# A change to a kernel

A Trainium2 kernel in raw Bass. Each change is traced through the code before it is run; then its result is given, and at the end why.

## The inputs

From the reference program:

~~~python
D_MODEL = 1024
BATCH = 1
SEQ = 512
DEPTH = 2
DEC_BATCH = 8
DEC_SEQ = 1
PAST_LEN = 1024
PAGE_SIZE = 128
N_MIXERS = 2
N_GLA_LAYERS = (DEPTH + 1) // 2
N_NSA_LAYERS = DEPTH // 2
D_FF = 4 * D_MODEL
EPS = 1e-6
GLA_HEADS = 4
GLA_DK_TOT = D_MODEL // 2
GLA_DV_TOT = D_MODEL
GLA_DK = GLA_DK_TOT // GLA_HEADS
GLA_DV = GLA_DV_TOT // GLA_HEADS
GLA_GATE_RANK = 16
GLA_TAU = 16.0
GLA_CHUNK = 64
GLA_IN = 2 * GLA_DK_TOT + 2 * GLA_DV_TOT + GLA_GATE_RANK
NSA_HEADS = 16
NSA_KV_HEADS = 4
NSA_GROUP = NSA_HEADS // NSA_KV_HEADS
HEAD_DIM = D_MODEL // NSA_HEADS
NSA_QD = NSA_HEADS * HEAD_DIM
NSA_KVD = NSA_KV_HEADS * HEAD_DIM
NSA_IN = NSA_QD + 6 * NSA_KVD + 3 * NSA_HEADS
L_CMP = 32
CMP_STRIDE = 16
CMP_HIDDEN = 4 * HEAD_DIM
L_SLC = 64
SLC_RATIO = L_SLC // CMP_STRIDE
N_SEL = 16
WINDOW = 512
NSA_QBLOCK = 64
ROT_DIM = HEAD_DIM // 4
ROPE_THETA = 500000.0
kernel_name = 'gla_nsa_hybrid_step'
~~~

The reference program's inputs, by name, type and shape:

~~~text
x_prompt: float32 [1, 512, 1024]
x_sample: float32 [8, 1, 1024]
state_gla: float32 [1, 8, 4, 128, 256]
cache_k_cmp: float32 [1, 80, 128, 4, 64]
cache_v_cmp: float32 [1, 80, 128, 4, 64]
cache_k_slc: float32 [1, 80, 128, 4, 64]
cache_v_slc: float32 [1, 80, 128, 4, 64]
cache_k_win: float32 [1, 8, 512, 4, 64]
cache_v_win: float32 [1, 8, 512, 4, 64]
page_table: int32 [8, 8]
norm_mix: float32 [2, 1024]
norm_mlp: float32 [2, 1024]
mlp_up: float32 [2, 1024, 4096]
mlp_down: float32 [2, 4096, 1024]
gla_w_in: float32 [1, 1024, 3088]
gla_w_gate2: float32 [1, 16, 512]
gla_b_gate: float32 [1, 512]
gla_g_out: float32 [1, 256]
gla_w_out: float32 [1, 1024, 1024]
nsa_w_in: float32 [1, 1024, 2608]
nsa_b_gate: float32 [1, 48]
nsa_g_q: float32 [1, 64]
nsa_g_k: float32 [1, 3, 64]
nsa_g_kcmp: float32 [1, 64]
nsa_cmp_pe: float32 [1, 2, 32, 64]
nsa_cmp_w1: float32 [1, 2, 32, 64, 256]
nsa_cmp_b1: float32 [1, 2, 256]
nsa_cmp_w2: float32 [1, 2, 256, 64]
nsa_w_out: float32 [1, 1024, 1024]
~~~

## The kernel

This version passes the check below. Parts that the changes do not touch are left out, as marked.

~~~python
import numpy as np
import concourse.bass as bass
from concourse import mybir
from contextlib import ExitStack
F32 = mybir.dt.float32
F32R = mybir.dt.float32r
BF16 = mybir.dt.bfloat16
I32 = mybir.dt.int32
ALU = mybir.AluOpType
ACT = mybir.ActivationFunctionType
AX = mybir.AxisListType
D = 1024
NP = 512
NS = 8
T = NP + NS
HT = T // 2
DC = D // 128
FF = 4 * D
FC = FF // 128
TT = NP // 128
EPS = 1e-6
NEG = -1e30
GH, DK, DV = 4, 128, 256
# ... lines 24 to 28 left out
KV, GQ = 4, 4
# ... lines 30 to 32 left out
CS = 16
# ... lines 34 to 38 left out
HH = PAST // CS
# ... lines 40 to 42 left out
PST = 5
LAG = 3
ROPED = {0, 1, 4, 5, 8, 9}
KOFF = [TT * SUB * (s * (s + 1) // 2) for s in range(NSUB + 1)]
# ... lines 47 to 50 left out
def _constant_columns():
    at = 0
# ... lines 53 to 60 left out
def _parameter_columns():
    at = 0
# ... lines 63 to 68 left out
def trunk(nc, ins, outs):
    ctx = ExitStack()
    with ctx:
# ... lines 72 to 80 left out
        at = {}
# ... lines 82 to 85 left out
        def carve(name, n):
            at[name] = (used[0], n)
            used[0] += n
            assert used[0] <= TOTAL, (name, used[0])
            return columns_of(used[0] - n, n)
        def cols(name, start, n):
            return columns_of(at[name][0] + start, n)
# ... lines 93 to 97 left out
        rstd = carve("rstd", T)
        rstd2 = carve("rstd2", T)
        eps_col = carve("eps_col", 1)
        identb = carve("identb", 64).bitcast(BF16)
        zerosb = carve("zerosb", 256).bitcast(BF16)
        used[0] = phase
        def C(name):
            a, n = CONSTS[name]
            return const[:, a:a + n]
        def P(name):
            a, n = PARAMS[name]
            return param[:, a:a + n]
        def part(name, start, *shape):
            return nc.alloc_sbuf_tensor_at(name, [128, *shape], F32R, offset=mem_base + 4 * start)
# ... lines 112 to 125 left out
        gq = carve("gq", GH * T).rearrange("p (h t) -> p h t", t=T)
        gk = carve("gk", GH * T).rearrange("p (h t) -> p h t", t=T)
        cum = carve("cum", GH * T).rearrange("p (h t) -> p h t", t=T)
        gr = carve("gr", DC * T).rearrange("p (c t) -> p c t", t=T)
        gv = carve("gv", 5 * D).rearrange("p (t n) -> p t n", n=D)
        assert used[0] == phase + 15520
        go = carve("go", DC * T).rearrange("p (c t) -> p c t", t=T)
        qe2 = carve("qe", 2 * NP).rearrange("p (s t) -> p s t", s=2)
        qp2 = carve("qp", 2 * NP).rearrange("p (s t) -> p s t", s=2)
        kd2 = carve("kd", 2 * NP).rearrange("p (s t) -> p s t", s=2)
        kp2 = carve("kp", 2 * KOFF[-1]).rearrange("p (s t) -> p s t", s=2)
# ... lines 137 to 153 stand in the diff
        sT = cols("hT", 0, 2 * D).rearrange("p (s c v) -> p s c v", s=2, c=TT)
        kdt2 = cols("hT", 2 * D, 2 * NP).rearrange("p (s c k) -> p s c k", s=2, c=TT)
        at2 = cols("hT", 3 * D, 2 * NP).rearrange("p (s c i) -> p s c i", s=2, c=TT)
        xin = cols("gr", 0, 4096).rearrange("p (t n) -> p t n", n=D)
        xins = cols("gv", 0, D)[0:NS, :]
        yout = cols("gq", 0, 4 * D).rearrange("p (t n) -> p t n", n=D)
        youts = cols("gv", 0, D)[0:NS, :]
# ... lines 161 to 186 left out
        nr2 = W(8 * T, 2 * T).rearrange("p (s t) -> p s t", s=2)
# ... lines 188 to 191 left out
        st2 = W(10 * T, 1024).rearrange("p (s n) -> p s n", s=2)
# ... lines 193 to 238 left out
        slot = [ctx.enter_context(nc.psum_tensor(f"slot{s}", [128, 2, 512], F32)) for s in range(4)]
        OUT_BANK, CMP_BANK = 4, 5
        slot += [slot[3][:, 0:1, :], slot[3][:, 1:2, :]]
        def sem(name):
            return ctx.enter_context(nc.semaphore(name))
# ... lines 244 to 250 left out
        gla_small_in = sem("gla_small_in")
        root_ready = sem("root_ready")
        bf_ready = sem("bf_ready")
# ... lines 254 to 262 left out
        heads_high_ready, ow_high_ready = sem("heads_high_ready"), sem("ow_high_ready")
# ... lines 264 to 272 left out
        gz_ready = sem("gz_ready")
        gv_ready = sem("gv_ready")
# ... lines 275 to 286 left out
        go_ready = sem("go_ready")
        s0_in = [sem(f"s0_in{g}") for g in range(2)]
        s0_scaled = sem("s0_scaled")
        s0_new = sem("s0_new")
        s0_out = [sem(f"s0_out{g}") for g in range(2)]
        od_full = sem("od_full")
        ogd_ready = sem("ogd_ready")
        qe_ready = sem("qe_ready")
        osq_ready = sem("osq_ready")
        on_ready = sem("on_ready")
# ... lines 297 to 363 left out
        def product(name, s):
            assert name not in turn
            turn[name] = (s, count[s])
            count[s] += 1
# ... lines 368 to 380 left out
        for c in range(GH):
            product(("gk", c), c % 2)
        for n in range(20):
            product(("gv", n), n % 2)
        for n in range(DC):
            product(("gr", n), n % 2)
# ... lines 387 to 398 stand in the diff
            product(("ms", 2 * layer + 1), 2)
            looped(("ff", layer), BLOCKS, [0, 1, 2, 3], PANELS)
# ... lines 401 to 417 left out
        for what, n in steps():
# ... lines 419 to 437 left out
        for what, r, sp in compression_steps():
# ... lines 439 to 474 left out
        for what, n in attention_steps():
# ... lines 476 to 505 left out
        def claim(eng, name, i=None, n=0):
            s, k = where(name, i, n)
            if not isinstance(k, int) or k > 0:
                eng.wait_ge(free[s], k)
            return slot[s], full[s]
        def await_product(eng, name, i=None, n=0):
            s, k = where(name, i, n)
            eng.wait_ge(full[s], k + 1)
            return slot[s], free[s]
# ... lines 515 to 539 left out
        def _(sp):
            assert CONSTS["ident"] == (0, 128)
            sp.dma_start(const[:, 0:128], ins["const"][:, 0:128]).then_inc(ident_in, 16)
            sp.dma_start(xins, ins["x_sample"].rearrange("b o n -> b (o n)")).then_inc(ident_in, 16)
# ... lines 544 to 547 left out
            sp.dma_start(param, ins["param"]).then_inc(consts_in, 16)
            sp.dma_start(const[:, 128:N_CONST], ins["const"][:, 128:N_CONST]).then_inc(consts_in, 16)
            def load_tile(t, s, k=None):
                k = t // 2 if k is None else k
                if not isinstance(k, int) or k > 0:
                    sp.wait_ge(tile_used[s], k)
                sp.dma_start(ring[:, s, :, :].rearrange("p c n -> p (c n)"),
                             ins["wt"][bass.ds(t, 1), :, :].rearrange("o p n -> p (o n)")
# ... lines 556 to 562 stand in the diff
                load_tile(t, t % 2)
            for g in range(2):
                sp.wait_ge(tile_used[g], TILE_GLA_OUT // 2)
# ... lines 566 to 571 stand in the diff
            def load_tiles(first, n):
                with sp.Fori(0, n // 2) as i:
                    for j in range(2):
# ... lines 575 to 577 left out
            for t in range(TILE_NSA_IN, TILE_NSA_OUT):
                load_tile(t, t % 2)
                if t == TILE_NSA_IN + 1:
                    sp.wait_ge(x_ready, X_FF0)
                    sp.dma_start(wgate.rearrange("p c n -> p (c n)"), ins["wgate"]).then_inc(nsa_small_in, 16)
                    sp.dma_start(w2.rearrange("p k c n -> p (k c n)"), ins["w2"]).then_inc(nsa_small_in, 16)
                    sp.dma_start(pages, ins["pages"]).then_inc(pages_in, 16)
                for i in {TILE_NSA_OUT - 2: range(3), TILE_NSA_OUT - 1: range(3, KINDS)}.get(t, ()):
                    sp.wait_ge(kvt_ready, 2 * i + 2)
                    for o, src in ((4 + 2 * i, kvt[:, 0:TT, 256 * i:256 * i + 256]),
                                   (5 + 2 * i, kvt[0:NS, TT, 256 * i:256 * i + 256])):
                        if o % 2 == 0:
                            dst = outs[o].rearrange("l o (t p) k d -> p (l o t) (k d)", p=128)
                        else:
                            dst = outs[o].rearrange("l b o k d -> (l b) (o k d)")
                        sp.dma_start(dst, src).then_inc(cmp_out if o in (4, 6) else kv_out, 16)
# ... lines 594 to 607 left out
            def win_load(cache, g, rows, s):
                sp.dma_start(rows, ins[cache][2 * g:2 * g + 2, :].rearrange("b (n f) -> (b n) f", n=HH)).then_inc(s, 16)
# ... lines 610 to 625 left out
        def _(pool):
            chain = [0]
            def link(ins_):
                chain[0] += 1
                ins_.then_inc(pool_chain, 1)
# ... lines 631 to 636 stand in the diff
                for s in range(NSUB):
                    w = SUB * (s + 1)
                    part = kp2[:, h % 2, KOFF[s]:KOFF[s + 1]].rearrange("p (c j) -> p c j", c=TT)
                    keys = gk[:, h, 0:NP].rearrange("p (c j) -> p c j", c=TT)[:, :, 0:w]
                    last = nc.gpsimd.tensor_tensor(part, part, keys, ALU.mult)
                last.then_inc(kp_ready, 1)
            def gla_weights_rest(n):
# ... lines 644 to 646 left out
                nc.gpsimd.tensor_tensor(gw_rest2[:, t % 2, :, columns], ring[:, t % 2, :, columns], high.bitcast(F32),
                                        ALU.subtract).then_inc(gw_rest_ready, 1)
            pool.wait_ge(wgr_high_ready, 1)
            nc.gpsimd.tensor_tensor(wgr_part[1][:, :, :], wgr, wgr_part[0][:, :, :].bitcast(F32), ALU.subtract)\
                .then_inc(wgr_rest_ready, 1)
            gla_weights_rest(0)
            for c in range(DC // 2):
                pool.wait_ge(mixed_high_ready, c + 1)
                nc.gpsimd.tensor_tensor(gh_part[1][:, c, :], hT[:, c, :], gh_part[0][:, c, :].bitcast(F32),
                                        ALU.subtract).then_inc(mixed_rest_ready[0], 1)
            for n in range(1, 6 * 4):
                gla_weights_rest(n)
                if n in (13, 15):
                    decay_keys((n - 13) // 2)
            def out_weights_rest(n):
                s, columns = (TILE_GLA_OUT + n // 4) % 2, slice(128 * (n % 4), 128 * (n % 4) + 128)
                pool.wait_ge(ow_high_ready, n + 1)
                nc.gpsimd.tensor_tensor(gw_rest2[:, s, :, columns], ring[:, s, :, columns],
                                        go_high_w[n % 4][:, :, :].bitcast(F32), ALU.subtract).then_inc(ow_rest_ready, 1)
            def out_rest(h):
                pool.wait_ge(heads_high_ready, h + 1)
# ... lines 668 to 670 left out
            for what, n in GLA_STEPS:
# ... lines 672 to 677 left out
                elif what == "nr" and n < 3:
                    pool.wait_ge(on_ready, n + 1)
                    o2, r2 = go[:, 2 * n:2 * n + 2, 0:NP], gr[:, 2 * n:2 * n + 2, 0:NP]
                    nc.gpsimd.tensor_tensor(o2, o2, r2, ALU.mult).then_inc(og_ready, 1)
                    if n == 2:
# ... lines 683 to 692 stand in the diff
                out_weights_rest(n)
            def gather(dst, cache, g, s):
                pool.indirect_dma_start(out=dst, out_offset=None, in_=ins[cache],
# ... lines 696 to 703 left out
            def projection_rest(n):
                pool.wait_ge(pw_high_ready, n + 1)
                if n == len(chunks):
                    nc.gpsimd.tensor_tensor(pw_part[0][1][:, :, 0:48], wgate, pw_part[0][0][:, :, 0:48].bitcast(F32),
                                            ALU.subtract).then_inc(pw_rest_ready, 1)
                    return
                t = TILE_NSA_IN + n // 4
                nc.gpsimd.tensor_tensor(pw_part[n % 2][1][:, :, :], ring[:, t % 2, :, 128 * (n % 4):128 * (n % 4) + 128],
                                        pw_part[n % 2][0][:, :, :].bitcast(F32), ALU.subtract).then_inc(pw_rest_ready, 1)
# ... lines 713 to 735 left out
            for r in range(10):
                nr = 128 if r % 5 < 4 else NP // CS
                pool.wait_ge(rows_in[r % 2], 16 * (r // 2 + 1))
                rows = rows16[r % 2][0:nr, :].rearrange("p (s k d) -> p k s d", s=CS, k=KV)
# ... lines 740 to 758 left out
            def scale_rows(n):
                w = 128 * (unit(n)[1] + 1)
                pool.wait_ge(weight_ready, n + 1)
                for a in range(2):
                    rows = pst[:, n % PST, a, 0:w]
# ... lines 764 to 777 left out
            for m in range(8):
# ... lines 779 to 799 left out
                rows = slc_keys if m < 4 else slc_values
# ... lines 801 to 807 left out
            pool.dma_start(outs[0].rearrange("o (t p) n -> p (o t) n", p=128), yout).then_inc(y_out, 16)
            pool.dma_start(outs[1].rearrange("b o n -> b (o n)"), youts).then_inc(y_out, 16)
            pool.wait_ge(y_out, 32)
            for g in range(2):
                pool.wait_ge(s0_out[g], 16)
# ... lines 813 to 816 left out
        def _(act):
            chain = [0]
            def link(ins_):
                chain[0] += 1
                ins_.then_inc(act_chain, 1)
                act.wait_ge(act_chain, chain[0])
            roots = [0]
            def root(out, name):
                ps, fr = await_product(act, name)
                nc.scalar.activation(halves(out), tok(ps), ACT.Sqrt, bias=eps_col).then_inc(root_ready, 1)
                roots[0] += 1
                act.wait_ge(root_ready, roots[0])
                act.sem_inc(fr, 1)
            def square(x_before, n, c):
                act.wait_ge(x_ready, x_before + c + 1)
# ... lines 832 to 838 stand in the diff
            nc.scalar.activation(wgr_part[0][:, :, :], wgr, ACT.Copy).then_inc(wgr_high_ready, 1)
            def gla_weights_high(n):
                t, columns, high = gla_weights(n)
                if n % 4 == 0:
                    act.wait_ge(tile_in[t % 2], 16 * (t // 2 + 1))
                nc.scalar.activation(high if t < 4 else high[:, :, :], ring[:, t % 2, :, columns], ACT.Copy)\
# ... lines 845 to 849 left out
            for c in range(DC):
                act.wait_ge(h_ready, c + 1)
                nc.scalar.activation(gh_part[0][:, c, :], hT[:, c, :], ACT.Copy).then_inc(mixed_high_ready, 1)
            ps, fr = await_product(act, "grank")
            nc.scalar.activation(halves(grank), ps[0:RANK, :, 0:HT], ACT.Copy).then_inc(grank_ready, 1)
            act.wait_ge(grank_ready, 1)
            act.sem_inc(fr, 1)
            for n in range(GH):
                ps, fr = await_product(act, ("gq", n))
                nc.scalar.activation(halves(gq[:, n, :]), tok(ps), ACT.Copy, scale=DK ** -0.5).then_inc(gz_ready, 1)
                act.wait_ge(gz_ready, n + 1)
# ... lines 861 to 863 left out
            for h in range(GH):
                ps, fr = await_product(act, ("gate", h))
                nc.scalar.activation(halves(cum[:, h, :]), tok(ps), ACT.Identity,
                                     bias=P("gla_b")[:, h:h + 1]).then_inc(gate_lin, 1)
                act.wait_ge(gate_lin, h + 1)
                act.sem_inc(fr, 1)
            for n in range(GH):
                ps, fr = await_product(act, ("gk", n))
                nc.scalar.activation(halves(gk[:, n, :]), tok(ps), ACT.Copy).then_inc(gz_ready, 1)
                act.wait_ge(gz_ready, GH + n + 1)
                act.sem_inc(fr, 1)
                gla_weights_high(8 + n)
            def exps_key(h):
# ... lines 877 to 879 left out
                nc.scalar.activation(kp2[:, h % 2, :], kp2[:, h % 2, :], ACT.Exp, scale=1 / TAU).then_inc(dif_exp, 1)
            def exps_query(h):
# ... lines 882 to 886 left out
                nc.scalar.activation(qe2[:, h % 2, :], cum[:, h, 0:NP], ACT.Exp, scale=1 / TAU)
                last_of = cum[:, h, 0:NP].rearrange("p (c j) -> p c j", c=TT)[:, :, 127]
                nc.scalar.activation(elast[:, h % 2, :], last_of, ACT.Exp, scale=1 / TAU).then_inc(qe_exp, 1)
            for n in range(20):
                if n == 0:
                    act.wait_ge(x_in[1], 16)
# ... lines 893 to 899 stand in the diff
                for block in {4: (12, 13), 9: (14, 15), 14: (16, 17)}.get(n, ()):
                    gla_weights_high(block)
                if n == 0:
                    link(nc.scalar.activation(logs, cum, ACT.Abs))
                elif n == 1:
                    link(nc.scalar.activation(logs, logs, ACT.Exp, scale=-1.0))
                elif n == 2:
                    nc.scalar.activation(logs, logs, ACT.Ln, bias=1.0).then_inc(gate_log, 1)
                elif n in (7, 11):
# ... lines 909 to 914 stand in the diff
                act.sem_inc(fr, 1)
                if n + 2 < DC:
                    gla_weights_high(18 + n)
            def out_weights_high(n):
                nc.scalar.activation(go_high_w[n % 4][:, :, :], ring[:, (TILE_GLA_OUT + n // 4) % 2, :,
                                                                    128 * (n % 4):128 * (n % 4) + 128],
                                     ACT.Copy).then_inc(ow_high_ready, 1)
# ... lines 922 to 927 stand in the diff
                    if h >= 2:
                        act.wait_ge(full[0], where(("u", h - 2))[1] + 1)
                    nc.scalar.activation(kdt2[:, h % 2, :, :], ps[:, 0, :].rearrange("p (c k) -> p c k", c=TT),
                                         ACT.Copy).then_inc(kt_ready, 1)
# ... lines 932 to 935 left out
                elif what == "xq":
                    exps_query(h)
# ... lines 938 to 945 stand in the diff
                    ps, fr = await_product(act, ("om", h))
                    if h >= 2:
                        act.wait_ge(on_ready, h - 1)
                    nc.scalar.activation((rstd2 if h % 2 else rstd)[:, 0:NP], ps[:, 0, :], ACT.Sqrt,
                                         bias=eps_col).then_inc(root_ready, 1)
                    roots[0] += 1
                    act.wait_ge(root_ready, roots[0])
# ... lines 953 to 959 left out
                elif what == "vb":
                    if h % 4 == 0:
                        act.wait_ge(s0_in[h // 4], 16)
                    for k in range(GH):
                        nc.scalar.activation(s0[:, h, k, :], s0[:, h, k, :], ACT.Copy,
                                             scale=edec[:, k, h:h + 1]).then_inc(s0_scaled, 1)
# ... lines 966 to 985 stand in the diff
            def projection_high(n):
                if n == len(chunks):
                    act.wait_ge(nsa_small_in, 32)
                    nc.scalar.activation(pw_part[0][0][:, :, 0:48], wgate, ACT.Copy).then_inc(pw_high_ready, 1)
# ... lines 990 to 993 left out
                nc.scalar.activation(pw_part[n % 2][0][:, :, :], ring[:, t % 2, :, 128 * (n % 4):128 * (n % 4) + 128],
                                     ACT.Copy).then_inc(pw_high_ready, 1)
            def nsa_out_weights_high(n):
                nc.scalar.activation(no_high_w[n % 4][:, :, :], ring[:, (TILE_NSA_OUT + n // 4) % 2, :,
                                                                    128 * (n % 4):128 * (n % 4) + 128],
                                     ACT.Copy).then_inc(ow_high_ready, 1)
            def feed_forward(layer, x_before):
                base = TILE_FF1 if layer else TILE_FF0
                def weights_high(i, k):
# ... lines 1003 to 1005 left out
                    nc.scalar.activation(w_part[k % 4][0][:, :, :], ring[:, s, :, 128 * (k % 4):128 * (k % 4) + 128],
                                         ACT.Copy).then_inc(w_high_ready, 1)
# ... lines 1008 to 1087 left out
            for what, r, sp in compression_steps():
# ... lines 1089 to 1104 left out
                elif what == "g":
# ... lines 1106 to 1109 left out
                    for c in range(2):
                        h2 = hid[:, c, :, :].rearrange("p m n -> p (m n)")[:, 0:rows_turned]
                        src = ps[:, c, 0:rows_turned] if g < 4 else ps[:, 1, 128 * c:128 * c + 128]
                        ins_ = nc.scalar.activation(h2, src, ACT.Gelu_apprx_tanh,
                                                    bias=hid_bias[:, 2 * kv + c:2 * kv + c + 1])
# ... lines 1115 to 1244 left out
        def _(dve):
            chain = [0]
            def link(ins_):
                chain[0] += 1
                ins_.then_inc(dve_chain, 1)
                dve.wait_ge(dve_chain, chain[0])
            roots = [0]
            def reciprocal_root(out):
                roots[0] += 1
                dve.wait_ge(root_ready, roots[0])
                link(nc.vector.reciprocal(out, out))
# ... lines 1256 to 1278 left out
            nc.vector.tensor_copy(identb, C("ident")).then_inc(bf_ready, 1)
# ... lines 1280 to 1300 left out
            def decay_exponents(h):
# ... lines 1302 to 1313 left out
                for s in range(NSUB):
                    w = SUB * (s + 1)
                    ref = SUB * s + SUB // 2 - 1
                    part = kp2[:, h % 2, KOFF[s]:KOFF[s + 1]].rearrange("p (c j) -> p c j", c=TT)
# ... lines 1318 to 1329 left out
            def causal(h):
                ps, fr = await_product(dve, ("at", h))
# ... lines 1332 to 1350 left out
                dve.wait_ge(st_ready, h + 1)
                dve.sem_inc(fr, 1)
            for h in range(2):
# ... lines 1354 to 1359 stand in the diff
                elif what == "db":
                    decay_keys(n)
                elif what == "dq":
                    decay_queries(n)
                elif what == "at":
# ... lines 1365 to 1367 left out
                elif what == "vb":
                    ps, fr = await_product(dve, ("vb", n))
                    vb = ps.rearrange("p a (h v) -> p (a h) v", h=2)
                    for h in range(GH):
                        dve.wait_ge(s0_scaled, GH * n + h + 1)
                        nc.vector.scalar_tensor_tensor(s0[:, n, h, :], vb[:, h, :], gk[:, h, NP + n:NP + n + 1],
                                                       s0[:, n, h, :], ALU.mult, ALU.add).then_inc(s0_new, 1)
                    dve.wait_ge(s0_new, GH * (n + 1))
                    dve.sem_inc(fr, 1)
                elif what == "nr":
                    scale = (rstd2 if n % 2 else rstd)[:, 0:NP]
                    reciprocal_root(scale)
                    for v in range(2):
# ... lines 1381 to 1397 stand in the diff
            dve.wait_ge(heads_high_ready, 5)
            nc.vector.tensor_tensor(go_part[1][:, 2 * GH - 2:2 * GH, 0:NP], o_last,
                                    go_part[0][:, 2 * GH - 2:2 * GH, 0:NP].bitcast(F32), ALU.subtract)\
                .then_inc(go_rest_ready["last_head"], 1)
            def add_to_x(name, before, layer):
                for c in range(DC):
# ... lines 1404 to 1408 left out
                    nc.vector.tensor_scalar(gx2[:, c % 2, :], xT[:, c, :],
                                            P("norm")[:, DC * (2 * layer + 1) + c:DC * (2 * layer + 1) + c + 1],
                                            None, ALU.mult).then_inc(gx_ready, 1)
                    add_squares(2 * layer + 1, c)
                    dve.wait_ge(h_high_ready, DC * layer + c + 1)
                    nc.vector.tensor_tensor(h_part[1][:, c, :], gx2[:, c % 2, :], h_part[0][:, c, :].bitcast(F32),
                                            ALU.subtract).then_inc(h_rest_ready, 1)
# ... lines 1416 to 1472 left out
            def add_rotated(n):
                kind, j = chunks[n]
                dve.wait_ge(cos_ready, turned[n] + 1)
                if kind == "q":
                    dst = nq[:, j, :]
                elif j < 4:
                    dst = z4[:, n % 4, :]
                else:
                    dst = nk[:, {4: 0, 5: 1, 8: 2, 9: 3}[j], :]
# ... lines 1482 to 1514 left out
                    link(nc.vector.tensor_copy(x[:, s, 512:514], cols("zerosb", 0, 2)))
# ... lines 1516 to 1660 left out
            link(nc.vector.tensor_tensor(fold, C("ident")[:, 0:32], C("ident")[:, 32:64], ALU.add))
            link(nc.vector.tensor_tensor(fold, fold, C("ident")[:, 64:96], ALU.add))
            link(nc.vector.tensor_tensor(fold, fold, C("ident")[:, 96:128], ALU.add))
# ... lines 1664 to 1756 left out
        def _(pe):
            mm = nc.tensor.matmul
            ident = C("ident")
# ... lines 1760 to 1810 left out
            for n in range(20):
# ... lines 1812 to 1814 left out
                rows = 128 if t < TT else NS
                ps, fu = claim(pe, ("gv", n))
                for k in range(DC):
                    high, rest = gw_high2[:, q % 2, k, :], gw_rest2[:, q // 2, k, 256 * (q % 2):256 * (q % 2) + 256]
                    for hp, w in ((0, high), (0, rest), (1, high)):
                        last = mm(ps[0:rows, 0, 0:256], gh_part[hp][:, k, 128 * t:128 * t + rows], w,
                                  start=k == 0 and w is high and hp == 0, stop=k == DC - 1 and hp == 1)
                last.then_inc(fu, 1)
                if n % 10 == 9:
# ... lines 1824 to 1838 stand in the diff
                if what == "kt":
                    pe.wait_ge(gdec_ready, h + 1)
                    ps, fu = claim(pe, ("kt", h))
                    for c in range(TT):
                        last = nc.tensor.transpose(ps[:, 0, 128 * c:128 * c + 128], kd2[:, h % 2, 128 * c:128 * c + 128], ident)
                    last.then_inc(fu, 1)
                elif what == "at":
# ... lines 1846 to 1851 stand in the diff
                            i0 = 128 * c + SUB * s
                            last = mm(ps[0:w, 0, i0:i0 + SUB], kp2[:, h % 2, KOFF[s] + w * c:KOFF[s] + w * c + w],
                                      qp2[:, h % 2, i0:i0 + SUB], start=False, stop=c == TT - 1 and s == NSUB - 1,
                                      skip_group_check=True)
# ... lines 1856 to 1863 left out
                elif what == "o":
# ... lines 1865 to 1868 left out
                    for v in range(2):
                        for c in range(TT):
# ... lines 1871 to 1873 left out
                            if c:
                                last = mm(o, sT[:, h % 2, c - 1, 128 * v:128 * v + 128],
                                          qe2[:, h % 2, 128 * c:128 * c + 128], start=False, stop=True)
                    last.then_inc(fu, 1)
                elif what == "vb":
                    if h:
# ... lines 1880 to 1900 stand in the diff
                    if n == 0 and k == 0:
                        pe.wait_ge(go_rest_ready["heads"], 3)
                        pe.wait_ge(go_rest_ready["decode"], 1)
# ... lines 1904 to 1907 left out
                split_products(ps, (go_high_w[n % 4], gw_rest2[:, t % 2, :, columns]), go_part, wait).then_inc(fu, 1)
# ... lines 1909 to 1929 left out
            for what, n in steps():
# ... lines 1931 to 1948 left out
                elif what == "gates":
                    pe.wait_ge(z_ready, len(chunks) + 1)
                    ps, fu = claim(pe, ("gates", 0))
                    for t in range(5):
                        rows = 128 if t < TT else NS
# ... lines 1954 to 2038 left out
            for what, n in attention_steps():
                if what == "cs":
# ... lines 2041 to 2043 left out
                    mm(sc, identb, hidden_b[:, t:t + 1, :].to_broadcast([128, 2 * GQ, CW]), start=True, stop=False,
                       skip_group_check=True)
# ... lines 2046 to 2138 left out
            for n, (g, half) in enumerate(jobs):
# ... lines 2140 to 2148 left out
                for o in range(2):
                    for p in range(2):
                        r = 64 * o + 32 * p
                        keys = kt4[n % 2][p].rearrange("q (s b n) -> q s b n", s=8, b=2)
                        last = mm(out[r:r + 32, :], lq4[:, p, 2 * g + o, :], keys[:, :, o, :], start=g == 0, stop=g == 3,
                                  skip_group_check=True)
# ... lines 2155 to 2158 left out
            parts = [sslw[:, HH * s:HH * s + 128] for s in range(CS + 1)] + \
# ... lines 2160 to 2221 left out
def constants():
# ... lines 2223 to 2225 left out
    parts = [np.eye(128, dtype=np.float32), tri,
# ... lines 2227 to 2238 left out
    parts.append(np.where(turns, np.where((d < half)[:, None], -1, 1) * np.sin(angle), 0).astype(np.float32))
    parts.append((p[:, None] // GQ == p[None, :] // GQ).astype(np.float32))
    parts.append((p[:, None] // 64 + 2 * (p[:, None] // 8 % 4) == np.arange(NS)[None, :]).astype(np.float32))
    parts.append(np.broadcast_to(np.arange(2, NBLK - 1, dtype=np.float32), (128, NBLK - 3)))
    parts.append((p % (PAGE // CS)).astype(np.float32)[:, None])
    q = np.arange(NP).reshape(TT, 128).T
# ... lines 2245 to 2253 stand in the diff
    a = {k: np.asarray(v) for k, v in inputs.items()}
    def tiles(m):
        k, n = m.shape
        return m.reshape(k // 1024, 8, 128, n // 512, 512).transpose(0, 3, 2, 1, 4).reshape(-1, 128, 4096)
    def skinny(m):
        return np.ascontiguousarray(m.reshape(8, 128, -1).transpose(1, 0, 2).reshape(128, -1))
# ... lines 2260 to 2276 left out
    const, sel = constants()
# ... lines 2278 to 2294 left out
    maps, ins = {}, {}
    for name, v in arrays.items():
        v = np.ascontiguousarray(v)
        maps[f"in_{name}"] = v
        ins[name] = nc.dram_tensor(f"in_{name}", v.shape, mybir.dt.from_np(v.dtype), kind="ExternalInput").ap()
# ... lines 2300 to 2302 left out
    outs = [nc.dram_tensor(f"out_{i:02d}", s, F32, kind="ExternalOutput").ap() for i, s in enumerate(shapes)]
# ... lines 2304 to 2306 left out
~~~

## The check

Each version is built for the chip and then run in the instruction-level simulator with its race detector on. The run must end, and the outputs must be finite and agree with the reference within bounds. A version can fail by a data race, a semaphore race, a deadlock, NaN or inf, wrong values, a read of memory that it has not written, or a refusal by the build. The simulator fills memory that was never written with NaN and refuses most reads of bytes that still belong to an earlier tile.

## Change 1, to the kernel above

~~~diff
--- before.py
+++ after.py
@@ -137,17 +137,24 @@
         grank = carve("grank", T)[0:RANK, :]
         gw2 = carve("gw2", GH * DK)[0:RANK, :]
         wgr = carve("wgr", DC * RANK).rearrange("p (c n) -> p c n", n=RANK)
-        sel = carve("sel", NS * 128)[0:NS, :].rearrange("b (s p) -> b s p", s=NS)
+        sel = carve("sel", NS * 128)[0:40, :]
         elast = carve("elast", 2 * TT).rearrange("p (s c) -> p s c", s=2)
         edec = carve("edec", GH * NS).rearrange("p (h b) -> p h b", h=GH)
         logs = cols("kp", 0, GH * T).rearrange("p (h t) -> p h t", t=T)
         osq = carve("osq", 2 * NP).rearrange("p (v t) -> p v t", v=2)
+        qm = carve("qm", GH * NS * NS).rearrange("p (h x) -> p h x", h=GH)
+        od_rows = carve("od_rows", DV)
+        osq_d = carve("osq_d", 2 * GH * NS)
+        rstd_d = carve("rstd_d", GH * NS)
+        gvd = carve("gvd", D)[0:NS, :]
         s0 = ring.rearrange("p s c n -> p (s c n)").rearrange("p (b h v) -> p b h v", b=NS, h=GH)
         gh_part = [part("gh_high", at["go"][0], DC, T), part("gh_rest", at["hT"][0], DC, T)]
         gw_high2 = part("gw_high", at["gr"][0], 2, DC, 256)
         gw_high_r = [part("gw_high_r0", at["osq"][0], DC, 128), part("gw_high_r1", at["grank"][0], DC, 128)]
         gw_rest2 = part("gw_rest", at["ring"][0], 2, DC, 512)
         wgr_part = [part("wgr_high", at["cum"][0], DC, RANK), part("wgr_rest", at["wgr"][0], DC, RANK)]
+        sel_part = part("sel_part", at["sel"][0], NS, 128)[0:40, :, :]
+        gvd_part = part("gvd_part", at["gv"][0] + 4 * D, D)
         go_part = [part("go_high", at["qp"][0], DC, T), part("go_rest", at["go"][0], DC, T)]
         go_high_w = [part(f"go_w_high{j}", at[name][0], DC, 128) for j, name in enumerate(("grank", "qe", "sel", "osq"))]
         assert at["kp"][0] + at["kp"][1] >= at["qp"][0] + DC * T
@@ -387,12 +394,11 @@
         GLA_STEPS = [(word[:2].strip("0123456789"), int(word[-1])) for word in
                      ("kt0 at0 vb0 da2 u0 xp2 kt1 at1 db2 st0 "
                       "o0 vb1 u1 xq2 dq2 sq0 om0 nr0 vb2 da3 xp3 st1 "
-                      "o1 kt2 at2 db3 vb3 u2 xq3 sq1 om1 nr1 kt3 at3 dq3 vb4 st2 "
-                      "o2 vb5 u3 sq2 om2 nr2 vb6 st3 o3 sq3 om3 vb7 nr3").split()]
+                      "o1 kt2 at2 db3 vb3 u2 xq3 sq1 om1 vb4 nr1 kt3 at3 dq3 vb5 st2 "
+                      "o2 vb6 u3 vb7 sq2 om2 dd0 nr2 dt0 st3 o3 dm0 sq3 om3 nr3").split()]
         for what, n in GLA_STEPS:
-            if what in ("kt", "at", "u", "o", "om", "vb"):
-                product((what, n), {"at": 3, "u": 0, "o": 1}.get(what, 2))
-        product("omd", 3)
+            if what in ("kt", "at", "u", "o", "om", "vb", "dt", "dm"):
+                product((what, n), {"at": 3, "u": 0, "o": 1, "dm": 3}.get(what, 2))
         for n in range(DC):
             product(("gout", n), n % 2)
         def mlp_products(layer):
@@ -556,7 +562,7 @@
                              if not isinstance(t, int) else ins["wt"][t, :, :]).then_inc(tile_in[s], 16)
             sp.dma_start(wgr.rearrange("p c n -> p (c n)"), ins["wgr"]).then_inc(gla_small_in, 16)
             sp.dma_start(gw2, ins["gw2"]).then_inc(gla_small_in, 16)
-            sp.dma_start(sel.rearrange("b s p -> b (s p)"), ins["sel"]).then_inc(gla_small_in, 16)
+            sp.dma_start(sel, ins["sel"]).then_inc(gla_small_in, 16)
             for t in range(2):
                 load_tile(t, t)
             for t in range(2, TILE_GLA_OUT):
@@ -566,6 +572,9 @@
                 sp.dma_start(s0[:, 4 * g:4 * g + 4, :, :], ins["state"][4 * g:4 * g + 4, :, :, :].rearrange("b h k v -> k b h v"))\
                     .then_inc(s0_in[g], 16)
             for g in range(2):
+                sp.wait_ge(s0_new, GH * NS // 2 * (g + 1))
+                sp.dma_start(outs[3].rearrange("l b h k v -> k (l b) h v")[:, 4 * g:4 * g + 4, :, :],
+                             s0[:, 4 * g:4 * g + 4, :, :]).then_inc(s0_out[g], 16)
                 sp.wait_ge(s0_out[g], 16)
                 sp.wait_ge(od_full, g + 1)
                 load_tile(TILE_GLA_OUT + g, g)
@@ -631,6 +640,8 @@
                 pool.wait_ge(pool_chain, chain[0])
             nc.gpsimd.memset(eps_col, EPS).then_inc(bf_ready, 1)
             nc.gpsimd.memset(cols("zerosb", 0, 256), 0.0).then_inc(bf_ready, 1)
+            nc.gpsimd.memset(cols("gv", 4 * D, D), 0.0).then_inc(bf_ready, 1)
+            nc.gpsimd.memset(cols("qm", 0, GH * NS * NS), 0.0).then_inc(bf_ready, 1)
             def decay_keys(h):
                 pool.wait_ge(dif_exp, h + 1)
                 pool.wait_ge(gz_ready, 2 * GH)
@@ -683,10 +694,6 @@
                         out_weights_rest(0)
                         out_rest(0)
                         out_rest(1)
-                elif what == "vb" and n % 4 == 3:
-                    pool.wait_ge(s0_new, GH * (n + 1))
-                    pool.dma_start(outs[3].rearrange("l b h k v -> k (l b) h v")[:, n - 3:n + 1, :, :],
-                                   s0[:, n - 3:n + 1, :, :]).then_inc(s0_out[n // 4], 16)
             out_weights_rest(1)
             out_rest(2)
             for n in range(2, DC):
@@ -832,7 +839,7 @@
                 if DC * n + c >= 2:
                     act.wait_ge(sum_ready, DC * n + c - 1)
                 nc.scalar.activation(sqt2[:, c % 2, :], xT[:, c, :], ACT.Square).then_inc(sq_ready, 1)
-            act.wait_ge(bf_ready, 3)
+            act.wait_ge(bf_ready, 5)
             for c in range(DC):
                 square(0, 0, c)
             act.wait_ge(gla_small_in, 48)
@@ -893,7 +900,7 @@
                 t = n % 5
                 rows = 128 if t < TT else NS
                 ps, fr = await_product(act, ("gv", n))
-                dst = gv[0:rows, t, 256 * (n // 5):256 * (n // 5) + 256]
+                dst = (gv[:, t, :] if t < TT else gvd)[:, 256 * (n // 5):256 * (n // 5) + 256]
                 nc.scalar.activation(dst, ps[0:rows, 0, 0:256], ACT.Copy).then_inc(gv_ready, 1)
                 act.wait_ge(gv_ready, n + 1)
                 act.sem_inc(fr, 1)
@@ -909,6 +916,8 @@
                     exps_query(n // 8)
                 elif n in (8, 13):
                     exps_key(n // 9)
+                elif n == 19:
+                    nc.scalar.activation(gvd_part[0:NS, :], gvd, ACT.Copy).then_inc(gv_ready, 1)
             for n in range(DC):
                 ps, fr = await_product(act, ("gr", n))
                 link(nc.scalar.activation(halves(gr[:, n, :]), tok(ps), ACT.Silu))
@@ -922,6 +931,12 @@
             def out_high(h):
                 nc.scalar.activation(go_part[0][:, 2 * h:2 * h + 2, 0:NP], go[:, 2 * h:2 * h + 2, 0:NP], ACT.Copy)\
                     .then_inc(heads_high_ready, 1)
+            def root_d():
+                ps, fr = await_product(act, ("dm", 0))
+                nc.scalar.activation(rstd_d, ps[:, 0, 0:GH * NS], ACT.Sqrt, bias=eps_col).then_inc(root_ready, 1)
+                roots[0] += 1
+                act.wait_ge(root_ready, roots[0])
+                act.sem_inc(fr, 1)
             for what, h in GLA_STEPS:
                 if what == "kt":
                     ps, fr = await_product(act, ("kt", h))
@@ -938,8 +953,23 @@
                 elif what == "o":
                     ps, fr = await_product(act, ("o", h))
                     nc.scalar.activation(go[:, 2 * h:2 * h + 2, 0:NP], ps[:, :, :], ACT.Copy).then_inc(go_ready, 1)
-                    act.wait_ge(go_ready, h + 1)
+                    act.wait_ge(go_ready, h + 1 + (h == GH - 1))
                     act.sem_inc(fr, 1)
+                elif what == "dd":
+                    act.wait_ge(od_full, 2)
+                    nc.scalar.activation(od_rows, slot[3][:, 1, 0:DV], ACT.Copy).then_inc(ogd_ready, 1)
+                elif what == "dt":
+                    ps, fr = await_product(act, ("dt", 0))
+                    od = ps[:, 0, 0:DV].rearrange("p (v h x) -> p h v x", v=2, h=GH)[:, :, :, 0:NS]
+                    nc.scalar.activation(go[:, :, NP:T].rearrange("p (h v) b -> p h v b", v=2), od, ACT.Copy)\
+                        .then_inc(go_ready, 1)
+                    nc.scalar.activation(osq_d.rearrange("p (v h b) -> p h v b", v=2, b=NS), od, ACT.Square)\
+                        .then_inc(osq_ready, 1)
+                    act.wait_ge(go_ready, GH)
+                    act.wait_ge(osq_ready, GH)
+                    act.sem_inc(fr, 1)
+                elif what == "dm":
+                    root_d()
                 elif what == "sq":
                     nc.scalar.activation(osq, go[:, 2 * h:2 * h + 2, 0:NP], ACT.Square).then_inc(osq_ready, 1)
                 elif what == "nr":
@@ -966,20 +996,9 @@
             out_weights_high(1)
             act.wait_ge(og_ready, 3)
             out_high(2)
-            act.wait_ge(od_full, 2)
-            od = slot[3][:, 1, 0:DC * NS].rearrange("p (b c) -> p c b", b=NS)
-            nc.scalar.activation(go[:, :, NP:T], od, ACT.Copy).then_inc(go_ready, 1)
-            nc.scalar.activation(osq[:, 0, 0:DC * NS].rearrange("p (c b) -> p c b", b=NS), od, ACT.Square)\
-                .then_inc(osq_ready, 1)
-            ps, fr = await_product(act, "omd")
+            act.wait_ge(ogd_ready, 2)
+            nc.scalar.activation(go_part[0][:, :, NP:T], go[:, :, NP:T], ACT.Copy).then_inc(heads_high_ready, 1)
             out_weights_high(2)
-            act.wait_ge(on_ready, GH)
-            nc.scalar.activation(rstd[:, 0:GH * NS], ps[:, 0, 0:GH * NS], ACT.Sqrt, bias=eps_col).then_inc(root_ready, 1)
-            roots[0] += 1
-            act.wait_ge(root_ready, roots[0])
-            act.sem_inc(fr, 1)
-            act.wait_ge(ogd_ready, 1)
-            nc.scalar.activation(go_part[0][:, :, NP:T], go[:, :, NP:T], ACT.Copy).then_inc(heads_high_ready, 1)
             act.wait_ge(og_last_ready, 1)
             out_high(3)
             out_weights_high(3)
@@ -1354,6 +1373,12 @@
                 decay_exponents(h)
                 decay_keys(h)
                 decay_queries(h)
+            dve.wait_ge(gv_ready, 21)
+            nc.vector.tensor_tensor(gvd_part[32:32 + NS, :], gvd, gvd_part[0:NS, :].bitcast(F32), ALU.subtract)\
+                .then_inc(gv_ready, 1)
+            dve.wait_ge(bf_ready, 5)
+            dve.wait_ge(gz_ready, GH)
+            nc.vector.tensor_copy(qm[:, :, 0:NS * NS:NS + 1], gq[:, :, NP:T]).then_inc(gv_ready, 1)
             for what, n in GLA_STEPS:
                 if what == "da":
                     decay_exponents(n)
@@ -1381,17 +1406,17 @@
                         last = nc.vector.scalar_tensor_tensor(go[:, 2 * n + v, 0:NP], go[:, 2 * n + v, 0:NP],
                                                               P("gla_g")[:, v:v + 1], scale, ALU.mult, ALU.mult)
                     last.then_inc(on_ready, 1)
-            scale = rstd[:, 0:GH * NS]
+                elif what == "dm":
+                    reciprocal_root(rstd_d)
+                    by_head = go[:, :, NP:T].rearrange("p (h v) b -> p h v b", v=2)
+                    for v in range(2):
+                        last = nc.vector.scalar_tensor_tensor(by_head[:, :, v, :], by_head[:, :, v, :], P("gla_g")[:, v:v + 1],
+                                                              rstd_d.rearrange("p (h b) -> p h b", b=NS), ALU.mult, ALU.mult)
+                    link(last)
+                    nc.vector.tensor_tensor(go[:, :, NP:T], go[:, :, NP:T], gr[:, :, NP:T], ALU.mult).then_inc(ogd_ready, 1)
             o_last, r_last = go[:, 2 * GH - 2:2 * GH, 0:NP], gr[:, 2 * GH - 2:2 * GH, 0:NP]
             dve.wait_ge(on_ready, GH)
             nc.vector.tensor_tensor(o_last, o_last, r_last, ALU.mult).then_inc(og_last_ready, 1)
-            reciprocal_root(scale)
-            by_head = go[:, :, NP:T].rearrange("p (h v) b -> p h v b", v=2)
-            for v in range(2):
-                last = nc.vector.scalar_tensor_tensor(by_head[:, :, v, :], by_head[:, :, v, :], P("gla_g")[:, v:v + 1],
-                                                      scale.rearrange("p (h b) -> p h b", b=NS), ALU.mult, ALU.mult)
-            link(last)
-            nc.vector.tensor_tensor(go[:, :, NP:T], go[:, :, NP:T], gr[:, :, NP:T], ALU.mult).then_inc(ogd_ready, 1)
             dve.wait_ge(heads_high_ready, 4)
             nc.vector.tensor_tensor(go_part[1][:, :, NP:T], go[:, :, NP:T], go_part[0][:, :, NP:T].bitcast(F32),
                                     ALU.subtract).then_inc(go_rest_ready["decode"], 1)
@@ -1824,15 +1849,13 @@
                     pe.wait_ge(fu, where(("gv", n))[1] + 1)
                     pe.sem_inc(tile_used[q // 2], 1)
             gla_products("gr", 4 * 4, DC)
-            pe.wait_ge(bf_ready, 3)
-            pe.wait_ge(gv_ready, 20)
+            pe.wait_ge(bf_ready, 5)
+            pe.wait_ge(gv_ready, 23)
             def decode_out(b):
+                pe.wait_ge(s0_new, GH * b + GH)
                 for h in range(GH):
-                    pe.wait_ge(s0_new, GH * b + h + 1)
-                    for v in range(2):
-                        n = DC * b + 2 * h + v
-                        last = mm(slot[3][:, 1, n:n + 1], s0[:, b, h, 128 * v:128 * v + 128], gq[:, h, NP + b:NP + b + 1],
-                                  start=True, stop=True)
+                    last = mm(slot[3][32 * h:32 * h + NS, 1, 0:DV], qm[:, h, NS * b:NS * b + NS], s0[:, b, h, :],
+                              start=False, stop=b == NS - 1, skip_group_check=True)
                 if b % 4 == 3:
                     last.then_inc(od_full, 1)
             for what, h in GLA_STEPS:
@@ -1846,6 +1869,8 @@
                     pe.wait_ge(kp_ready, h + 1)
                     ps, fu = claim(pe, ("at", h))
                     mm(ps[:, 0, :], identb, zerosb, start=True, stop=False, skip_group_check=True)
+                    if h == 0:
+                        mm(ps[:, 1, :], identb, zerosb, start=True, stop=False, skip_group_check=True)
                     for c in range(TT):
                         for s in range(NSUB):
                             w = SUB * (s + 1)
@@ -1880,21 +1905,29 @@
                         decode_out(h - 1)
                     ps, fu = claim(pe, ("vb", h))
                     for a in range(2):
-                        last = mm(ps[:, a, :], sel[:, h, :], gv[0:NS, TT, 512 * a:512 * a + 512], start=True, stop=True)
+                        last = mm(ps[:, a, :], sel_part[:, h, :], gvd_part[0:40, 512 * a:512 * a + 512], start=True, stop=True)
+                    last.then_inc(fu, 1)
+                elif what == "dd":
+                    decode_out(NS - 1)
+                elif what == "dt":
+                    ps, fu = claim(pe, ("dt", 0))
+                    pe.wait_ge(ogd_ready, 1)
+                    for v in range(2):
+                        last = nc.tensor.transpose(ps[:, 0, 128 * v:128 * v + 128], od_rows[:, 128 * v:128 * v + 128], ident)
+                    last.then_inc(fu, 1)
+                elif what == "dm":
+                    pe.wait_ge(osq_ready, GH)
+                    ps, fu = claim(pe, ("dm", 0))
+                    for v in range(2):
+                        last = mm(ps[:, 0, 0:GH * NS], C("mean_v"), osq_d[:, GH * NS * v:GH * NS * v + GH * NS],
+                                  start=v == 0, stop=v == 1)
                     last.then_inc(fu, 1)
                 elif what == "om":
-                    pe.wait_ge(osq_ready, h + 1)
+                    pe.wait_ge(osq_ready, h + 1 + (h == GH - 1))
                     ps, fu = claim(pe, ("om", h))
                     for v in range(2):
                         last = mm(ps[:, 0, :], C("mean_v"), osq[:, v, :], start=v == 0, stop=v == 1)
                     last.then_inc(fu, 1)
-            decode_out(NS - 1)
-            pe.wait_ge(osq_ready, GH + 1)
-            ps, fu = claim(pe, "omd")
-            squares_d = osq[:, 0, 0:DC * NS].rearrange("p (h v b) -> p h v b", v=2, b=NS)
-            for v in range(2):
-                last = mm(ps[:, 0, 0:GH * NS], C("mean_v"), squares_d[:, :, v, :], start=v == 0, stop=v == 1)
-            last.then_inc(fu, 1)
             for n in range(DC):
                 t, columns = TILE_GLA_OUT + n // 4, slice(128 * (n % 4), 128 * (n % 4) + 128)
                 def wait(k):
@@ -2245,9 +2278,10 @@
     end = CS * np.arange(CW) + 2 * CS - 1
     end[NBP:] = NP
     parts.append(np.where(end[None, None, :] <= q[:, :, None], 0, NEG).astype(np.float32).reshape(128, -1))
-    sel = np.zeros((NS, NS, 128), np.float32)
+    sel = np.zeros((40, NS, 128), np.float32)
     sel[np.arange(NS), np.arange(NS)] = 1
-    return np.concatenate(parts, 1), sel.reshape(NS, -1)
+    sel[np.arange(NS) + 32, np.arange(NS)] = 1
+    return np.concatenate(parts, 1), sel.reshape(40, -1)
 def kernel(**inputs):
     from concourse import bacc
     from concourse.bass_utils import run_bass_kernel_spmd
~~~

### Trace

1. Diff in order.
- Buffers: `sel` grows to 40 rows; new `qm` (256 words), `od_rows` (256), `osq_d` (64), `rstd_d` (32), `gvd` (1024); F32R aliases `sel_part` and `gvd_part` (gv words 4D to 5D).
- Steps: `dd`, `dt` (slot 2), `dm` (slot 3) are added, `omd` goes, and `vb` and `nr` are reordered.
- sp: loads 40-row `sel` and stores state per half on `s0_out`, formerly done by pool.
- pool: two memsets, `bf_ready` 3 to 5.
- ACT: `gvd`, its rounded copy, `root_d`, `dd`/`dt`/`dm`; the tail shrinks.
- DVE: the `gvd` remainder, the `qm` diagonal, `dm`.
- PE: zeroing of slot 3 bank 1, row-form `decode_out`, split `vb`, `dt`, `dm`.
- Host: `sel` gets ones at rows s and s+32.

2. Space. The new carves are 1632 words, 6528 bytes per partition. `carve` asserts against TOTAL, but TOTAL and the start of this phase are left out, so no sum can be formed. The existing overlays still fit: `go_w_high` on `sel` needs 8*128 = 1024 words, and `sel` has 1024.

3. Is every byte of `gvd_part[0:40]` written before PE reads it? Pool memsets words 4D to 5D on all partitions. ACT waits for `bf_ready` 5 early, then writes rows 0 to 7. DVE waits for `gv_ready` 21 and writes rows 32 to 39; ACT's earlier wait orders that write after the memset too. Rows 8 to 31 stay zero. PE waits for `bf_ready` 5 and `gv_ready` 23. `gvd` itself gets columns at n = 4, 9, 14, 19, and the rounded copy follows `act.wait_ge(gv_ready, 20)`. The increments run 20, 21 (ACT), 22, 23 (DVE), so none can meet another's wait.

4. Are these operands legal? The DVE subtract has both inputs starting at partition 0 and its output at 32, so the two inputs share a quadrant, as the Trainium skill's VectorE page asks. `sel_part` has no writer under its own name: its bytes come from the DMA into `sel`, with zeros and ones that rounding leaves exact. ACT's `gla_small_in` 48 wait leads PE through the later products. The Trainium skill does not say whether the builder wants an F32R writer by name; this remains a small risk. Numerically, high row s plus remainder row s+32 gives v back, since `sel` has ones in both rows.

5. `qm`: is the diagonal right? `qm[:, :, 0:64:9]` has 8 entries, at 0, 9, ..., 63. Block `8b:8b+8` therefore holds q_b in column b and zeros elsewhere. DVE waits for `bf_ready` 5 (memset) and `gz_ready` 4 (all gq), and PE for `gv_ready` 23. Product b adds zero to every other row, so row 32h+b ends as q_b times state b.

6. Do the accumulate bits hold? At `at0` PE runs `mm(ps[:, 1, :], identb, zerosb, start=True...)`: 128 partitions by 512 columns, zeros written and bits set. The first `decode_out` is at `vb1`. `at1` to `at3` and `dm` start only in bank 0 of slot 3; the Trainium skill's PSUM page limits a start's clear to its own bank. So bits in bank 1 stay set and all later products add. Output starts 0, 32, 64, 96 with 8 columns are legal column tiles. Rows 8 to 31 of each quadrant read as zero, not as unwritten memory.

7. Readout. ACT's `dd` waits for `od_full` 2, copies [128, 256], and increments `ogd_ready` to 1; PE's `dt` waits for it. Each transpose puts row 32h+b in column 32h+b, and `(v h x)` with x = 32, cut to 8, picks b. `osq_d` is ordered (v h b), so `osq_d[:, 32v:32v+32]` is (h b), matching `rstd_d`.

8. Do the counts agree? `go_ready`: o0 to o2 give 3, dt 4, o3 5; the last o waits for 5. `osq_ready`: sq0 to sq2 give 3, dt 4, sq3 5; dm waits for 4, om3 for 5, om2 for 3. `root_ready`: ACT's order is nr2, dm, nr3, and DVE's reciprocals follow the same order. `heads_high_ready`: out_high(2) gives 3, decode 4, out_high(3) 5, as DVE expects.

9. Can the new order block? Slot 2 runs om1, vb4, kt3, vb5, vb6, vb7, om2, dt0, om3. For vb4, PE needs om1 freed by ACT's nr1; ACT reaches it after vb4's scaling, which needs only `s0_in`. DVE does vb4 before nr1. At the end PE's om2 needs vb7 freed and `osq_ready` 3; PE's dd needs `s0_new` 32 from DVE's vb7; ACT's dd then runs and nr2 frees slot 2; PE's dt follows. PE's dm needs at3 freed by DVE. ACT's root_d precedes sq3, and om3 waits for that. No cycle appears.

10. The moved state store. sp waits for `s0_new` 16 and 32, which DVE alone raises in order, so each half is complete. `load_tile` overwrites a ring half only after `s0_out[g]` 16 and `od_full` g+1. Pool's final wait on `s0_out` still has its increment. sp's earlier work includes both `s0_in` loads, so the wait starves nobody.

11. Removed waits. The old tail's wait for `omd` guarded `out_weights_high(2)`, which overwrites `sel`. Now `ogd_ready` 2 precedes it: DVE's dm, after root_d, after PE's dm, which is later than vb7's matmuls in PE order. `osq`, overwritten by weight 3, was last read by om3, awaited in nr3. sq3 rewrites `osq` after nr2 awaited om2. Those guards hold.

12. DVE's new waits before the loop: gv 0 to 19 depend on `decay_exponents` of heads 0 and 1, already issued ahead. Closed by that program order.

13. Are the early memsets safe from other users? `xins` covers gv words 0 to D, not 4D onward; `gw_high2` takes 4096 of gr's 4160 words. The scratch regions behind `W` are left out, as is any other `bf_ready` wait, so neither is guessed at.

14. Weighing: no printed line gives a fault. The riskiest new access is row-form accumulation into slot 3 bank 1, closed by the zeroing `mm` at `at0` and `od_full` 2. What remains is an unseen overlap or a builder rule on `sel_part`. The forecast is a pass.

Verdict before the run: it passes the check (chance of passing: 75 in 100).

### Result

The version read memory that it had not written, or went out of bounds.

~~~text
RuntimeError: Attempt to read data for sbuf tensor sel_part_69 (id: 31) accessed memory that's potentially conflicting with
  - phase (line 77, 
~~~

## Trying a fix

The message, cut after "phase (line 77, ", refuses a read through `sel_part_69` because its bytes still belong to `phase`. The change loads `sel` by DMA under the carved name, while PE's `vb` reads `sel_part[:, h, :]`, an overlay on the same bytes. No line writes `sel_part`. The line that set this off is `sel_part = part(...)` without a converting write, unlike `wgr_part[1]`, which is written in place over `wgr`. The same slip sits in `gvd_part[0:40, ...]`: rows 0 to 7 and 32 to 39 are written by that name, but rows 8 to 31 only by the memset through `cols("gv", 4 * D, D)`. A repair that keeps PE's reads through the overlays must write all 40 rows of both through them before PE. At `n == 19` ACT already follows both sources and precedes `gv_ready` 21.

~~~diff
--- before.py
+++ after.py
@@ -918,4 +918,6 @@
                     exps_key(n // 9)
                 elif n == 19:
+                    link(nc.scalar.activation(sel_part, sel.rearrange("b (s p) -> b s p", s=NS), ACT.Copy))
+                    link(nc.scalar.activation(gvd_part[0:40, :], gv[0:40, TT, :], ACT.Copy))
                     nc.scalar.activation(gvd_part[0:NS, :], gvd, ACT.Copy).then_inc(gv_ready, 1)
             for n in range(DC):
~~~

ACT has waited for `gla_small_in` 48 and `bf_ready` 5, and each `link` completes before the copy that raises `gv_ready` to 21. DVE's remainder follows 21 and PE follows 23, so no count changes. Zeros and ones survive rounding, and no space is added. The risks are a left-out early user of the last `gv` tile and a fault behind this one in the decode accumulation or readout, which the stopped run had not reached. A pass is more likely than not. Chance of passing: 72 in 100.

The patched version passed the check.

The run confirms the patch as a whole, not on a chip. It only quiets the check: ACT copies zeros and ones onto themselves, and the products are the same. The `gvd_part` zero copy was not run alone, so its need is unproven. "So no count changes" holds for `gv_ready` only: the two `link` calls raise `act_chain` by 2, and `link` counts them itself. Two linked copies now precede `gv_ready` 21. The lines that allocate `phase` are left out; that the carved views lie in it is inferred from the message.

## Why change 1 failed

The deciding rule is the check's own: most reads of bytes that still belong to an earlier tile are refused, whatever value they hold. Before the change PE read the selector and the decode values as `sel[:, h, :]` and `gv[0:NS, TT, ...]`, the same carved views that the DMA and ACT had written.

Only the checker objects: address and bytes are the same, ACT's `gla_small_in` wait precedes the products PE consumes, and zeros and ones lose nothing to rounding.

The trace in hindsight. Step 4 met the place: "`sel_part` has no writer under its own name: its bytes come from the DMA into `sel`". It then asked whether the builder wants an F32R writer and called this "a small risk". The check's own rule, about bytes that belong to an earlier tile, was not applied to that sentence.

The printed code shows the pattern: `wgr_part[0]`, `go_part[0]` and `gw_rest2` are each written by an engine through their own name before PE uses them, and `sel_part` was not until the patched version.

Step 3 leaves the same question open: "Rows 8 to 31 stay zero" is true of the bytes, but the memset wrote them as `gv` columns and PE reads them as `gvd_part`. No run tested that place alone. Step 14's forecast followed from these two steps. Its "no printed line gives a fault" is false: the allocation of `sel_part`, the DMA into `sel` and PE's read of `sel_part` are all printed.

The counts in steps 2, 3 and 8 hold when recounted for the version they trace.

To carry over. When a change reads an aliased SBUF tensor made by a second allocation over the same bytes, check that the bytes read no longer belong to the earlier tensor, as when they were last written through the new name; equal bytes under the old name are refused by this checker in most reads.
